# A change to a kernel

A Trainium2 kernel in raw Bass. Each change is traced through the code before it is run; then its result is given, and at the end why.

## The inputs

From the reference program:

~~~python
D_MODEL = 1024
BATCH = 1
SEQ = 256
DEPTH = 1
N_MEM = 256
SSD_EXPAND = 2
D_INNER = SSD_EXPAND * D_MODEL
SSD_HEAD_DIM = 64
SSD_HEADS = D_INNER // SSD_HEAD_DIM
SSD_GROUPS = 4
SSD_STATE = 128
CONV_WIDTH = 4
SSD_CHUNK = 128
XBC_DIM = D_INNER + 2 * SSD_GROUPS * SSD_STATE
MLA_HEADS = 16
QK_NOPE_DIM = 64
QK_ROPE_DIM = 32
QK_HEAD_DIM = QK_NOPE_DIM + QK_ROPE_DIM
V_HEAD_DIM = 64
Q_LORA_RANK = 384
KV_LORA_RANK = 256
ROPE_THETA = 10000.0
Q_BLOCK = 128
XA_HEADS = 4
XA_HEAD_DIM = D_MODEL // XA_HEADS
N_EXPERT_GROUPS = 4
EXPERTS_PER_GROUP = 8
N_EXPERTS = N_EXPERT_GROUPS * EXPERTS_PER_GROUP
TOP_K = 2
D_EXPERT = 256
RMS_EPS = 1e-6
IN_SPLITS = (D_INNER, XBC_DIM, SSD_HEADS, Q_LORA_RANK, KV_LORA_RANK, QK_ROPE_DIM, D_MODEL, D_MODEL)
IN_PROJ_DIM = D_INNER + XBC_DIM + SSD_HEADS + Q_LORA_RANK + KV_LORA_RANK + QK_ROPE_DIM + 2 * D_MODEL
PLE_DIM = 256
MIX_WIDTH = D_MODEL
HG_WIDTH = D_MODEL // 2
HG_HEADS = 4
HG_DK = HG_WIDTH // HG_HEADS
HG_CHUNK = 64
def setup_inputs(seed=0):
    out = dict(first_inputs(seed))
    for name, value in second_inputs(seed + 1).items():
        if name != "x":
            out[name + "_2"] = value
    return out
def setup_inputs(seed=0):
    import zlib
    import numpy as np
    out = dict(_drawn_inputs(seed))
    spreads = {}
    factors = {'ssd_norm': 3.183,
     'q_a_norm': 8.0,
     'kv_a_norm': 4.364,
     'norm_xattn': 5.792,
     'norm_mem': 3.575,
     'b_router_group': 22.523,
     'b_router_expert': 25.839,
     'hg_out_norm_2': 2.814,
     'norm_moe': 6.75,
     'sb_out_norm_2': 2.807}
    for name, (base, spread) in spreads.items():
        noise = np.random.default_rng([zlib.crc32(name.encode()), seed]).standard_normal(out[name].shape)
        drawn = base * np.exp(spread * noise) if base else spread * noise
        out[name] = jnp.asarray(drawn.astype(out[name].dtype))
    for name, factor in factors.items():
        out[name] = (out[name] * factor).astype(out[name].dtype)
    return out
~~~

## The kernel

This version passes the check below. Parts that the changes do not touch are left out, as marked.

~~~python
import itertools
import numpy as np
import concourse.bass as bass
from concourse import mybir
F32 = mybir.dt.float32
F32R = mybir.dt.float32r
I32 = mybir.dt.int32
U8 = mybir.dt.uint8
ALU = mybir.AluOpType
ACT = mybir.ActivationFunctionType
AX = mybir.AxisListType
KB = 1024
NEG = -1.0e30
EPS = 1e-6
NRAW = 4
PIECE = 2048
CAP = 32
LOGEXP, SILU, SIGM = "natural_log_exp_and_others", "silu_and_others", "sigmoid_and_others"
class Marks:
    def __init__(self, nc):
        self.nc, self.sems, self.count, self.value = nc, {}, {}, {}
# ... lines 22 to 25 left out
    def did(self, name, *label, by=1):
        self.count[name] = self.count.get(name, 0) + by
        if label:
            self.value[label] = name, self.count[name]
        return self.sem(name), by
    def at(self, *label):
# ... lines 32 to 35 left out
    def now(self, name):
        return self.sem(name), self.count.get(name, 0)
class Once:
    def __init__(self, e):
        self.e, self.done = e, {}
    def wait_ge(self, sem, n):
        if sem is None:
            assert isinstance(self.e, Idle), n
            return
        key = sem.name
        if self.done.get(key, 0) < n:
            self.done[key] = n
            self.e.wait_ge(sem, n)
# ... lines 49 to 62 left out
class Banks:
    def __init__(self, marks, tiles, name):
        self.marks, self.tiles, self.name = marks, tiles, name
# ... lines 66 to 68 left out
    def take(self, *use, among=(0, 1, 2, 3, 4, 5, 6, 7)):
# ... lines 70 to 72 left out
        n = self.uses.get(b, 0)
        self.uses[b] = n + 1
        self.of[use] = b
        self.marks.value["emptied", *use] = f"{self.name}{b}", n + 1
        return self.tiles[b], (self.marks.sem(f"{self.name}{b}"), n)
    def ps(self, *use):
        return self.tiles[self.of[use]]
    def emptied(self, *use):
        return self.marks.did(f"{self.name}{self.of[use]}")
def constants():
    p = np.arange(128)
    ident = np.eye(128, dtype=np.float32)
    qk = np.where(p[None, :] <= p[:, None], 0.0, NEG).astype(np.float32)
    sl = np.where(p[None, :] >= p[:, None], 0.0, NEG).astype(np.float32)
    st = np.where(p[None, :] > p[:, None], 0.0, NEG).astype(np.float32)
    tri = (p[:, None] >= p[None, :]).astype(np.float32)
    perm = np.zeros((128, 128), np.float32)
# ... lines 90 to 94 left out
    inv = (np.float32(10000.0) ** (-(np.arange(16, dtype=np.float32)) / np.float32(16))).astype(np.float32)
    extra = np.zeros((128, 128), np.float32)
    extra[:, 0] = inv[p % 16]
    extra[:, 1] = np.where(p % 32 < 16, -1.0, 1.0)
    extra[:, 8:40] = np.arange(32, dtype=np.float32)[None, :]
    extra[:, 40:72] = 32 - np.arange(32, dtype=np.float32)[None, :]
    cst = np.concatenate([ident, qk, sl, st, tri, perm, extra], axis=1)
    masks = np.zeros((128, 7, 128), np.float32)
# ... lines 103 to 106 left out
    reset = np.tile((np.arange(1024) % 64 != 0).astype(np.float32)[None, :], (128, 1))
    slots = np.concatenate([np.tile(np.arange(128, dtype=np.float32)[None, :], (128, 1)),
                            (128 * np.arange(16)[None, :] + p[:, None]).astype(np.float32)], axis=1)
    return {"c_slots": slots, "c_mat": cst, "c_masks": masks.reshape(128, 7 * 128).astype(np.uint8), "c_reset": reset}
# ... lines 111 to 113 left out
def turned(a):
    return a.T.reshape(-1, 128, a.shape[0]).transpose(1, 0, 2).reshape(128, -1)
def columns(a):
    return a.reshape(-1, 128).T
# ... lines 118 to 122 left out
def weights(I):
    parts = []
    def add(name, w, cols):
        kt = w.shape[0] // 128
        parts.append((name, kt, w[:, cols].reshape(kt, 128, -1).transpose(1, 0, 2).reshape(128, -1)))
    def several(name, w, c0, n, step=256):
        for c in range(c0, c0 + n, step):
            add(name, w, slice(c, c + step))
    w_in, w2, wgu, wdn = I["w_in"][0], I["w_in_2"][0], I["w_gate_up_2"][0], I["w_down_2"][0]
    add("dt", np.tile(w_in[:, 5120:5152], 4), slice(None))
# ... lines 133 to 135 left out
    add("ck", np.concatenate([w_in[:, 5664:5792], np.tile(w_in[:, 5792:5824], 4)], axis=1), slice(None))
    several("z", w_in, 0, 2048)
    several("gate_ssd", w_in, 5824, 1024)
    several("ssd_out", I["w_ssd_out"][0], 0, 1024, 128)
    for q in range(4):
        w = I["w_q_b"][0][:, 384 * q:384 * q + 384].reshape(3, 128, 4, 96).transpose(1, 0, 2, 3)
        nope, rope, swap = w[..., :64], w[..., 64:], np.concatenate([w[..., 80:], w[..., 64:80]], axis=-1)
        heads = [np.concatenate([rope, swap, nope] if h % 2 else [nope, rope, swap], axis=-1)[:, :, h] for h in range(4)]
        parts.append(("q_b", 3, np.stack(heads, axis=2).reshape(128, -1)))
    for q in range(2):
        w = I["w_kv_b"][0][:, 1024 * q:1024 * q + 1024].reshape(2, 128, 8, 2, 64).transpose(1, 0, 3, 2, 4)
        parts.append(("kv_b", 2, w.reshape(128, -1)))
    several("gate_mla", w_in, 6848, 1024)
    several("mla_out", I["w_mla_out"][0], 0, 1024)
    several("w_o", I["w_o"][0], 0, 1024)
    several("xk", I["w_xkv"][0], 0, 1024)
    several("xq", I["w_xq"][0], 0, 1024)
    several("xv", I["w_xkv"][0], 1024, 1024)
# ... lines 154 to 161 stand in the diff
    several("sk", w2, 2560, 512)
    several("hv", w2, 1024, 512)
    several("sv", w2, 3072, 512)
    several("hg", w2, 1536, 512)
    several("w_out2", I["w_out_2"][0], 0, 1024)
    for name, c in ffn_order():
        if name == "down":
            add("f_down", wdn[256 * c:256 * c + 256], slice(None))
        else:
            add("f_" + name, wgu, slice(256 * c, 256 * c + 256) if name == "gate" else slice(2816 + 256 * c, 3072 + 256 * c))
    add("ple_proj", I["ple_proj_2"][0], slice(None))
    several("ple_gate", I["ple_gate_2"][0], 0, 1024)
    return parts
def build(nc, I, out, parts, vectors):
    at = [(nc.sbuf_base + 63) // 64 * 64]
    def sb(name, shape, dt, offset=None):
        n = 1 if dt == U8 else 4
        for s in shape[1:]:
            n *= s
        if offset is None:
# ... lines 182 to 192 stand in the diff
    H = sb("H", [128, 8, 256], F32)
    t_at = at[0]
    T8, T8b = sb("T8", [128, 8, 256], F32), sb("T8b", [128, 8, 256], F32)
    cst_at = at[0]
    cst, ones = sb("cst", [128, 896], F32), sb("ones", [128, 128], F32)
    vec = sb("vec", [128, 256], F32)
    small = sb("small", [128, 64], F32)
    rs_at = at[0]
    rs, ru = sb("rs", [128, 512], F32), sb("ru", [128, 256], F32)
    cs_at = at[0]
    cs = sb("cs", [128, 2, 256], F32)
    sm_at = at[0]
    sm = sb("sm", [128, 64], F32)
    rbase = at[0]
    size = nc.sbuf_usable_end // 64 * 64 - rbase
    made = {}
    def R(name, shape, dt, offset):
        if name not in made:
            n = 4
            for s in shape[1:]:
                n *= s
            assert offset + n <= size, (name, offset + n, size)
            made[name] = sb(name, shape, dt, rbase + offset)
        return made[name]
    sums = nc.dram_tensor("sums", (32, 256), F32)
    psum = [nc.alloc_psum_tensor(f"ps{i}", [128, 512], F32) for i in range(8)]
    marks = Marks(nc)
    did, at_, now = marks.did, marks.at, marks.now
    bank, sbank, dbank, tbank, ebank = (Banks(marks, psum, n) for n in ("bank", "sbank", "dbank", "tbank", "ebank"))
# ... lines 222 to 225 left out
    dtb, alog, epsc, nea = small[:, 0:1], small[:, 1:2], small[:, 2:3], small[:, 3:4]
    dsk, brt, rcol, rcol8, rmoe = small[:, 4:20], small[:, 20:56], small[:, 56:58], small[:, 58:60], small[:, 60:62]
    pieces, place, offset = [], {}, 0
    for name, kt, n in parts:
        pieces.append((offset, kt, n // kt))
        place.setdefault(name, []).append(len(pieces) - 1)
        offset += 128 * n
    first = {name: p[0] for name, p in place.items()}
    moe0, moe1 = first["e_gate"], first["hz"]
# ... lines 235 to 256 stand in the diff
    def turn_of(i):
        return i if i < moe0 else i - moe1 + moe0
    for i in range(len(pieces)):
        home.append(stock[(i - moe0) % len(stock)] if plain(i) else ("raw", turn_of(i) % NRAW))
        since.append(held.get(home[i]))
        held[home[i]] = ("used" if plain(i) or i in unsplit else "split", i)
        split_since.append([])
        if not plain(i) and i not in unsplit:
            for x in ("whi", "wlo"):
# ... lines 266 to 271 stand in the diff
        return tuple(x[turn_of(i) % 3][:, 0:n].rearrange("p (a b) -> p a b", a=kt) for x in (hi, lo))
    def plain_of(i):
        return raw_of(i).rearrange("p (a b) -> p a b", a=pieces[i][1])
    col, vec_at, nvec = {}, {}, 0
    for name, n in vectors.items():
        vec_at[name] = nvec
        col[name] = vec[:, nvec:nvec + n]
        nvec += n
    final_pre = vec[:, nvec:nvec + 8]
    cw, cb = col["conv_w"], col["conv_b"]
# ... lines 282 to 296 left out
    G, G2 = R("G", [128, 8, 256], F32, 0), T8
    XCh, XCl = R("XCh", [128, 5, 256], F32R, 16 * KB), R("XCl", [128, 5, 256], F32R, 21 * KB)
    qn = R("qn", [128, 12, 256], F32, 26 * KB), R("qn3", [128, 4, 256], F32, 10 * KB)
    kn, V = (R("kn", [128, 8, 256], F32, 38 * KB), T8b), R("V", [128, 2, 1024], F32, 46 * KB)
# ... lines 301 to 306 left out
    memT = sb("memT", [128, 8, 256], F32, xu_at)
# ... lines 308 to 314 left out
    wr, lg = R("wr", [128, 8, 36], F32, 16 * KB), R("lg", [128, 2, 40], F32, 16 * KB + 1152)
# ... lines 316 to 318 left out
    pgrp, comb = sb("pgrp", [128, 8, 2, 2], F32, sm_at), sb("comb", [128, 2, 128], F32, cs_at)
    combT, posrow = sb("combT", [128, 256], F32, cs_at + KB), R("posrow", [128, 2, 256], F32, 74 * KB)
    slots, wsl = R("slots", [128, 144], F32, 72 * KB), R("wsl", [128, 16], F32, 72 * KB + 576)
    strict = R("strict", [128, 128], F32, 74 * KB)
    eq = [R("speq0", [128, 256], F32, 72 * KB + 640), sb("speq1", [128, 128], F32, cst_at + 5 * 512)]
    XT = sb("XT", [128, 2, 1024], F32, xu_at)
    Y = sb("Y", [128, 1024], F32, xu_at + 8 * KB)
    Xg = sb("Xg", [128, 8, 128], F32, xu_at + 12 * KB)
    Pg, shs = sb("Pg", [128, 2, 128], F32, rs_at), sb("sphs", [128, 256], F32, rs_at + KB)
    aT, PT = sb("aT", [128, 2, 128], F32, rs_at + 2 * KB), sb("PT_", [128, 256], F32, cst_at + 512)
    iota128, sid = slots[:, 0:128], slots[:, 128:144]
    T8d = sb("T8d", [128, 8, 256], F32, xu_at)
    dhs = [sb(f"moehs{j}", [128, 2, 256], F32, xu_at + (8 + 2 * j) * KB) for j in range(4)]
    reset, masks = R("reset", [128, 1024], F32, 70 * KB), sb("masks", [128, 896], U8, rbase + 75 * KB)
# ... lines 333 to 344 left out
    def sz_(g):
        return (T8, T8b)[g // 2][:, 4 * (g % 2):4 * (g % 2) + 4, :]
# ... lines 347 to 350 left out
    Zs = [six(T8), R("Z1", [128, 4, 384], F32, 28 * KB)[:, :, :]]
    Sps = [six(T8b), R("Sp1", [128, 4, 384], F32, 34 * KB)[:, :, :]]
# ... lines 353 to 370 left out
        for _ in range(n):
            pe.matmul(ps, ones[:, :], ones[:, :])
    def pe_program(pe):
# ... lines 374 to 401 left out
        def chunks_late(name, cs, xh, xl, kt, ready, late, between=None, lead=False):
# ... lines 403 to 446 left out
        def chunk_plain(i, x, ready, *use, among=(0, 1, 2, 3, 4, 5, 6, 7), ks=(0, 1, 2, 3, 4, 5, 6, 7), banks=ebank,
# ... lines 448 to 453 left out
            w.wait_ge(*at_("loaded", i))
# ... lines 455 to 469 left out
        def slim(i, ps):
            wt = plain_of(i)
            w.wait_ge(*at_("loaded", i))
# ... lines 473 to 476 left out
        ps, free = bank.take("dt")
        slim(first["dt"], ps[:, 0:256])
        ps, free = bank.take("n_mix", "ms")
        row_sum("n_mix", ps[:, 0:256], T8).then_inc(*did("norm_pe", "n_mix", "ms"))
# ... lines 481 to 483 left out
        ps, free = bank.take("dtk")
# ... lines 485 to 558 left out
        for _ in side:
# ... lines 560 to 573 left out
        for q in range(4):
# ... lines 575 to 577 left out
            w.wait_ge(*at_("n_qa", "lo", 0))
            for r in range(2):
# ... lines 580 to 583 left out
                for j in range(2):
                    f = slice(256 * r + 128 * j, 256 * r + 128 * j + 128)
# ... lines 586 to 590 left out
        for q in range(2):
            i = first["kv_b"] + q
            h, l = split_of(i)
            w.wait_ge(*at_("n_ckv", "lo", 0))
# ... lines 595 to 611 left out
        def mla_scores(g):
            ps0, free = bank.take("sc0", g)
            w.wait_ge(*free)
            pss = []
            for j in range(2):
                ps, free = bank.take("sc1", g, j)
                w.wait_ge(*free)
                pss.append(ps)
            w.wait_ge(*at_("mla", "k_rope"))
            w.wait_ge(*at_("emptied", "qn", g, 1))
            w.wait_ge(*at_("emptied", "kn", 1, 1))
            for hl in range(4):
                hd = 4 * g + hl
                q, k = q_heads(hd, 1)[:, 0, :], kn[hd % 2][:, hd // 2, :]
                t0 = pe.matmul(ps0[:, 128 * hl:128 * hl + 128], q[:, 0:128], k[:, 0:128])
                if hl == 3:
                    t0.then_inc(*did("mla_pe", "sc0", g))
                t1 = pe.matmul(pss[hl // 2][:, 256 * (hl % 2):256 * (hl % 2) + 256], q[:, 128:256], k)
            t1.then_inc(*did("mla_pe", "sc1", g))
        def mla_turn(g):
            pss = []
            for j in range(3):
                ps, free = bank.take("pT", g, j)
                w.wait_ge(*free)
                pss.append(ps)
# ... lines 637 to 649 left out
            for j in range(2):
                for r in range(2):
                    hl, o = 2 * j + r, 64 * r
                    hd = 4 * g + hl
                    pe.matmul(ps[o:o + 64, 256 * j:256 * j + 256], V[:, 0, 64 * hd:64 * hd + 64], PT0[:, hl, :], start=True, stop=False)
                    t = pe.matmul(ps[o:o + 64, 256 * j + 128:256 * j + 256], V[:, 1, 64 * hd:64 * hd + 64], PT1[:, hl, :], start=False, stop=True)
            t.then_inc(*did("mla_pe", "o", g))
        def gate_mla(c):
            chunk("gate_mla", c, XUh, XUl, 8, u_ready)
# ... lines 659 to 668 stand in the diff
        mla_turn(2)
        gate_mla(2)
        mla_values(2)
        gate_mla(3)
        mla_turn(3)
        chunks_late("mla_out", (0, 1), OAh, OAl, 8, lambda k: at_("emptied", "o", k // 2), 6, between=lambda: mla_values(3), lead=True)
        for c in range(2, 4):
            chunk("mla_out", c, OAh, OAl, 8, lambda k: at_("emptied", "o", k // 2))
        chunks_late("w_o", (0, 1), MXh, MXl, 8, lambda k: at_("mix", "lo", k // 2), 6)
        chunk("w_o", 2, MXh, MXl, 8, lambda k: at_("mix", "lo", k // 2))
        norm_sum("n_mem", 8)
        chunk("w_o", 3, MXh, MXl, 8, lambda k: at_("mix", "lo", k // 2), lead=True)
        for c in range(4):
            chunk("xk", c, MMh, MMl, 8, lambda k: at_("n_mem", "lo", k // 4), lead=c == 2)
            if c == 1:
                norm_sum("n_xattn", 8)
        for c in range(4):
            chunk("xq", c, XVh, XVl, 8, lambda k: at_("n_xattn", "lo", k // 4))
# ... lines 687 to 720 left out
        for c in range(4):
            chunk("xo", c, OXh, OXl, 8, lambda k: at_("emptied", "xo_h", k // 2), lead=c == 0)
        lg_ps, free = bank.take("lg")
        w.wait_ge(*free)
        w.wait_ge(*at_("dma", "router"))
        def logits(ks):
            for k in ks:
                w.wait_ge(*at_("n_moe", "x", k // 2))
                for j in range(2):
                    t = pe.matmul(lg_ps[:, 64 * j:64 * j + 36], T8b[:, k, 128 * j:128 * j + 128], wr[:, k, :],
# ... lines 731 to 733 left out
        ps, free = bank.take("n_moe", "ms")
        w.wait_ge(*free)
        w.wait_ge(*at_("n_moe", "acc"))
        for j in range(2):
            for h in range(2):
                t = pe.matmul(ps[:, 4 * j:4 * j + 4], T8[:, h, 128 * j:128 * j + 128], ones[:, 0:4], start=h == 0, stop=h == 1)
        t.then_inc(*did("norm_pe", "n_moe", "ms"))
        logits((6, 7)).then_inc(*did("route_pe", "lg_ps"))
        for q in range(2):
            for j in range(2):
                ps, free = bank.take("xtok", j, q)
                w.wait_ge(*free)
                for r in range(4):
                    t = pe.transpose(ps[:, 128 * r:128 * r + 128], T8b[:, 4 * q + r, 128 * j:128 * j + 128], ident)
                t.then_inc(*did("route_pe", "xtok", j, q))
        ps, free = bank.take("count")
        w.wait_ge(*free)
        constant_products(pe, ps[:, 64:192], 9)
        w.wait_ge(*at_("route", "sel"))
# ... lines 753 to 755 left out
        ps, free = bank.take("rank")
# ... lines 757 to 760 left out
        w.wait_ge(*at_("route", "flag"))
# ... lines 762 to 786 left out
        ps, free = ebank.take("rcol")
# ... lines 788 to 842 left out
        def stick_rem(g):
            Sp = Sps[g]
            w.wait_ge(*at_("sb", "sp", g))
# ... lines 846 to 852 left out
        def stick_out(g):
# ... lines 854 to 856 left out
            w.wait_ge(*at_("sb", "a", g))
# ... lines 858 to 900 left out
        ps, free = ebank.take("n_post1", "ms")
# ... lines 902 to 908 left out
        ps, free = ebank.take("ffn", "gate", 0, among=(0, 1, 2, 3))
# ... lines 910 to 924 left out
        def ffn_down(c):
# ... lines 926 to 930 left out
            w.wait_ge(*at_("ffn", "lo", c))
# ... lines 932 to 940 left out
        ps, free = ebank.take("n_ffn", "ms", among=(0, 1, 2, 3))
        w.wait_ge(*free)
        row_sum("n_ffn", ps[:, 0:256], T8).then_inc(*did("norm_pe", "n_ffn", "ms"))
# ... lines 944 to 951 left out
        w.wait_ge(*at_("pt", "lo"))
# ... lines 953 to 964 left out
        ps, free = ebank.take("n_post2", "ms", among=(4, 5, 6, 7))
        w.wait_ge(*free)
        row_sum("n_post2", ps[:, 0:256], T8).then_inc(*did("norm_pe", "n_post2", "ms"))
# ... lines 968 to 984 left out
    def pe_dense(pe, w):
        for use in routed:
            w.wait_ge(*at_("emptied", *use))
        ps, free = dbank.take("dcombT", among=(0, 1, 2, 3))
        w.wait_ge(*free)
        w.wait_ge(*at_("route", "comb"))
# ... lines 991 to 993 left out
        ps, free = dbank.take("rrow", among=(0, 1, 2, 3))
# ... lines 995 to 1001 left out
        for _, free in yb:
            w.wait_ge(*free)
        def up(n, e):
# ... lines 1005 to 1008 left out
            w.wait_ge(*at_("loaded", i))
# ... lines 1010 to 1013 left out
        def down(e):
            i = expert["down", e]
            x = plain_of(i)
            w.wait_ge(*at_("loaded", i))
# ... lines 1018 to 1035 left out
    def pe_sparse(pe, w):
        for use in routed:
            w.wait_ge(*at_("emptied", *use))
        def gather(g):
# ... lines 1040 to 1052 left out
            w.wait_ge(*at_("route", "comb"))
# ... lines 1054 to 1069 left out
        def up(g):
            ps, free = sbank.take("up", g, among=(0, 1))
            w.wait_ge(*free)
            for n, name in enumerate(("gate", "up")):
                for e in range(4 * g, 4 * g + 4):
                    w.wait_ge(*at_("loaded", expert[name, e]))
# ... lines 1076 to 1090 left out
        def down(g):
# ... lines 1092 to 1097 left out
            for e in range(4 * g, 4 * g + 4):
                w.wait_ge(*at_("loaded", expert["down", e]))
# ... lines 1100 to 1132 left out
    def pe_last(pe, w):
        w.wait_ge(*at_("last", "act"))
        w.wait_ge(*at_("last", "shs"))
        ps, free = tbank.take("turn", among=(0,))
# ... lines 1137 to 1141 left out
        for e in range(28, 32):
            w.wait_ge(*at_("loaded", expert["down", e]))
# ... lines 1144 to 1160 left out
    def act_program(act):
# ... lines 1162 to 1169 left out
        def ahead(last, stop):
            while state["split"] <= last and state["split"] < stop:
# ... lines 1172 to 1175 left out
                w.wait_ge(*at_("loaded", i))
# ... lines 1177 to 1181 left out
                copy(h[:, 0:n], r).then_inc(*did("w_hi", "hi", i))
        def upcoming(name, c, stop=moe0):
            ahead(first[name] + c + 2, stop)
        def norm(nm, src, nt, D, gain, src_at, free_at, ng=1, hs=None, banks=bank):
# ... lines 1186 to 1190 left out
            act.activation(T8[:, 0:m, :], src[:, 0:m, :], ACT.Square).then_inc(*did("norm_act", nm, "sq" if n % 2 == 0 else "squares"))
# ... lines 1192 to 1204 left out
            if hs is not None:
                for i, (k0, k1) in enumerate(cuts):
                    w.wait_ge(*at_(nm, "dst", i))
                    copy(hs[:, k0:k1, :], T8b[:, k0:k1, :]).then_inc(*did("norm_act", nm, "hi", i))
# ... lines 1209 to 1222 left out
        def upper_x(nm, c):
            f = slice(2 * c, 2 * c + 2)
            w.wait_ge(*at_(nm, "x", 2 * c + 1))
            copy(XUh[:, f, :], XP[:, f, :]).then_inc(*did("norm_act", nm, "hi", c))
# ... lines 1227 to 1229 left out
        act.dma_start(vec[:, 0:nvec], I["c_vec"]).then_inc(*did("vec", "dma", "vec", by=16))
        act.dma_start(small[:, :], I["c_small"]).then_inc(*did("const", "dma", "const", by=16))
# ... lines 1232 to 1238 left out
        for c in range(4):
            w.wait_ge(*at_("n_mix", "dst", c))
            copy(XUh[:, 2 * c:2 * c + 2, :], T8b[:, 2 * c:2 * c + 2, :]).then_inc(*did("norm_act", "n_mix", "hi", c))
        ahead(first["bc"], moe0)
        s1, s2, s3 = T8[:, 4, :], T8[:, 5, :], T8[:, 6, :]
        w.wait_ge(*at_("dt", "raw"))
# ... lines 1245 to 1256 left out
        late = []
# ... lines 1258 to 1322 left out
        def ya_upper(g):
            f = slice(4 * g, 4 * g + 4)
            w.wait_ge(*at_("n_ya", g, "dst"))
            w.wait_ge(*at_("y", 3, 3))
            copy(YAh[:, f, :], xs[:, f, :]).then_inc(*did("norm_act", "n_ya", "hi", g))
        side = ssd()
        for c in range(8):
# ... lines 1330 to 1332 left out
            evac((T8, T8b)[c // 4][:, 2 * c % 8:2 * c % 8 + 2, :], "z", c)
# ... lines 1334 to 1360 left out
        def low():
            yield from norm("n_qa", qa, 3, 384, col["q_a_norm"], ("emptied", "ck", 0), [("n_ya", "lo", 3)], hs=XCh)
            yield
            yield from norm("n_ckv", ckv, 2, 256, col["kv_a_norm"], ("emptied", "ck", 0), [("n_qa", "lo", 0)], hs=XCh[:, 3:5, :])
# ... lines 1365 to 1393 left out
        def turned_p(g):
            w.wait_ge(*at_("pT", g))
            if g:
                w.wait_ge(*at_("o", g - 1))
            for j in range(2):
                copy(PT0[:, 2 * j:2 * j + 2, :], halves(bank.ps("pT", g, j))).then_inc(*bank.emptied("pT", g, j))
            copy(PT1[:, :, :], halves(bank.ps("pT", g, 2), 4)).then_inc(*bank.emptied("pT", g, 2))
        def values(g):
            w.wait_ge(*at_("o", g))
            copy(OAh[:, 2 * g:2 * g + 2, :], halves(bank.ps("o", g))).then_inc(*did("mla_act", "mla", "oh", g))
        def gate_mla(c):
            upcoming("gate_mla", c)
# ... lines 1406 to 1417 stand in the diff
        gate_mla(2)
        values(2)
        gate_mla(3)
        turned_p(3)
        table(SIGM)
        w.wait_ge(*at_("emptied", "gate_mla", 3))
        act.activation(G2[:, :, :], G2[:, :, :], ACT.Sigmoid).then_inc(*did("mix_act", "mix", "sig2"))
        values(3)
        def mix_upper(c):
            w.wait_ge(*at_("mix", "sum", c))
            copy(MXh[:, 2 * c:2 * c + 2, :], G[:, 2 * c:2 * c + 2, :]).then_inc(*did("mix_act", "mix", "hi", c))
# ... lines 1429 to 1434 left out
        side = norm("n_mem", memT, 8, 1024, col["norm_mem"], ("dma", "mem"), [("mix", "lo", 3)], hs=MMh)
# ... lines 1436 to 1441 left out
        side = norm("n_xattn", H, 8, 1024, col["norm_xattn"], ("emptied", "w_o", 3), [("n_mem", "lo", 1)], hs=XVh)
# ... lines 1443 to 1473 left out
        for c in range(4):
            upcoming("xo", c)
            w.wait_ge(*at_("n_xattn", "lo", 1))
            w.wait_ge(*at_("emptied", "xo", c))
            square("n_moe", T8, H[:, 2 * c:2 * c + 2, :], c)
            if c < 3:
                for k in (2 * c, 2 * c + 1):
                    t = copy(T8b[:, k, :], H[:, k, :], scale=col["norm_moe"][:, k:k + 1])
# ... lines 1482 to 1489 left out
        for q in range(2):
            for j in range(2):
                w.wait_ge(*at_("xtok", j, q))
                copy(XT[:, j, 512 * q:512 * q + 512], bank.ps("xtok", j, q)[:, :], scale=rmoe[:, j:j + 1]).then_inc(*bank.emptied("xtok", j, q))
        w.wait_ge(*at_("route", "e_in"))
        e4 = rt[:, 32:40].rearrange("p (j n) -> p j n", j=2)
        act.activation(e4, e4, ACT.Exp).then_inc(*did("route_act", "route", "e"))
        w.wait_ge(*at_("route", "dl"))
        act.activation(rt[:, 14:16], rt[:, 10:12], ACT.Exp).then_inc(*did("route_act", "route", "w"))
        w.wait_ge(*at_("route", "flag"))
# ... lines 1500 to 1542 left out
        def chain(t):
            t.then_inc(*did("hg_act"))
            w.wait_ge(*now("hg_act"))
# ... lines 1546 to 1572 left out
        def soft_z(g):
# ... lines 1574 to 1579 left out
            act.activation(Sp, Sp, ACT.Ln, bias=1.0, scale=1.0).then_inc(*did("sb_act", "sb", "ln", g))
        def stick_a(g):
            w.wait_ge(*at_("emptied", "srem", 4 * g + 3))
            act.activation(Zs[g], Zs[g], ACT.Exp).then_inc(*did("sb_act", "sb", "a", g))
# ... lines 1584 to 1614 left out
        for nm, x, k0 in (("n_sb", "osb", 4), ("n_hg", "oh", 0)):
            for q in range(2):
                k = k0 + 2 * q
                w.wait_ge(*at_(x, q))
                act.activation(T8[:, k:k + 2, :], halves(ebank.ps(x, q)), ACT.Square).then_inc(*did("norm_act", nm, "squares"))
# ... lines 1620 to 1625 left out
        def upper_mix(i):
            w.wait_ge(*at_("mi", "x", 2 * i))
            w.wait_ge(*at_("mi", "x", 2 * i + 1))
            copy(MIh[:, 4 * i:4 * i + 4, :], T8b[:, 4 * i:4 * i + 4, :]).then_inc(*did("mi_act", "mi", "hi", i))
# ... lines 1630 to 1655 left out
        copy(PTh[:, :, :], pT[:, :, :]).then_inc(*did("ffn_act", "pt", "hi"))
# ... lines 1657 to 1660 left out
        def up_act(c):
# ... lines 1662 to 1664 left out
            copy(fah[c % 2][:, :, :], fhs[c % 2][:, :, :]).then_inc(*did("ffn_act", "ffn", "hi", c))
# ... lines 1666 to 1681 left out
        for c in range(4):
            w.wait_ge(*at_("post2", c))
            copy(XUh[:, 2 * c:2 * c + 2, :], H[:, 2 * c:2 * c + 2, :]).then_inc(*did("hx_act", "hx", "hi", c))
# ... lines 1685 to 1744 left out
    def dve_program(dve):
        w = Once(dve)
        state = {"split": 0}
        def ahead(last, stop):
            while state["split"] <= last and state["split"] < stop:
# ... lines 1750 to 1753 left out
                w.wait_ge(*at_("hi", i))
# ... lines 1755 to 1757 left out
        def upcoming(name, c, stop=moe0):
            ahead(first[name] + c + 2, stop)
        def rest(l, src, h):
            return dve.tensor_tensor(l, src, h.bitcast(F32), ALU.subtract)
        def norm(nm, src, nt, D, gain, dst, src_at, free_at, ng=1, hl=None):
# ... lines 1763 to 1767 left out
            if m2 < n:
                dve.tensor_tensor(T8[:, m2:n, :], src[:, m2:n, :], src[:, m2:n, :], ALU.mult).then_inc(*did("norm_dve", nm, "sq2"))
# ... lines 1770 to 1794 left out
            if hl is not None:
                for i, (k0, k1) in enumerate(cuts):
                    w.wait_ge(*at_(nm, "hi", i))
                    rest(hl[1][:, k0:k1, :], T8b[:, k0:k1, :], hl[0][:, k0:k1, :]).then_inc(*did("norm_dve", nm, "lo", i))
# ... lines 1799 to 1801 left out
        def lower_x(nm, c):
            f = slice(2 * c, 2 * c + 2)
            w.wait_ge(*at_(nm, "hi", c))
            rest(XUl[:, f, :], XP[:, f, :], XUh[:, f, :]).then_inc(*did("norm_dve", nm, "lo", c))
# ... lines 1806 to 1828 left out
        for c in range(4):
            f = slice(2 * c, 2 * c + 2)
            w.wait_ge(*at_("dma", "x", c))
            dve.tensor_tensor(T8[:, f, :], H[:, f, :], H[:, f, :], ALU.mult).then_inc(*did("norm_dve", "n_mix", "sq", c))
# ... lines 1833 to 1845 left out
        for c in range(4):
            f = slice(2 * c, 2 * c + 2)
            w.wait_ge(*at_("n_mix", "x", 2 * c + 1))
            dve.tensor_tensor(T8b[:, f, :], XP[:, f, :], ru2, ALU.mult).then_inc(*did("norm_dve", "n_mix", "dst", c))
# ... lines 1850 to 1853 left out
        dve.tensor_scalar(s1, s1, dtb, None, ALU.add).then_inc(*did("dt_dve", "dt", "raw"))
        for c in range(4):
            f = slice(2 * c, 2 * c + 2)
            w.wait_ge(*at_("n_mix", "hi", c))
            rest(XUl[:, f, :], T8b[:, f, :], XUh[:, f, :]).then_inc(*did("norm_dve", "n_mix", "lo", c))
# ... lines 1859 to 1866 left out
        w.wait_ge(*at_("dt", "raw"))
# ... lines 1868 to 1882 left out
        def chain(t, sem):
            t.then_inc(*did(sem))
            w.wait_ge(*now(sem))
# ... lines 1886 to 1956 left out
        def ya_lower(g):
            f = slice(4 * g, 4 * g + 4)
            w.wait_ge(*at_("n_ya", "hi", g))
            rest(YAl[:, f, :], xs[:, f, :], YAh[:, f, :]).then_inc(*did("norm_dve", "n_ya", "lo", g))
# ... lines 1961 to 2039 left out
        def low():
            yield from norm("n_qa", qa, 3, 384, col["q_a_norm"], T8b, ("emptied", "ck", 0), [], hl=(XCh, XCl))
            yield
            yield from norm("n_ckv", ckv, 2, 256, col["kv_a_norm"], T8b, ("emptied", "ck", 0), [], hl=(XCh[:, 3:5, :], XCl[:, 3:5, :]))
# ... lines 2044 to 2075 left out
        def scores(g):
            P0, s = Pm0s[g % 2], sm[:, 32 * (g % 2):32 * (g % 2) + 32]
            w.wait_ge(*at_("sc0", g))
            if g > 1:
                w.wait_ge(*at_("pT", g - 2))
            dve.scalar_tensor_tensor(out=P0[:, :, :], in0=halves(bank.ps("sc0", g), 4), scalar=SC, in1=nqk4,
                                     op0=ALU.mult, op1=ALU.add).then_inc(*bank.emptied("sc0", g))
            w.wait_ge(*at_("sc1", g))
            for j in range(2):
                v, P1 = halves(bank.ps("sc1", g, j)), Pm1s[g % 2][j]
                dve.tensor_scalar(P1[:, :, 0:128], v[:, :, 0:128], SC, None, ALU.mult)
                dve.scalar_tensor_tensor(out=P1[:, :, 128:256], in0=v[:, :, 128:256], scalar=SC,
                                         in1=n_qk.unsqueeze(1).broadcast_to([128, 2, 128]),
                                         op0=ALU.mult, op1=ALU.add).then_inc(*bank.emptied("sc1", g, j))
            w.wait_ge(*at_("emptied", "sc0", g))
            dve.tensor_reduce(s[:, 0:4], P0[:, :, :], AX.X, ALU.max)
            for j in range(2):
                w.wait_ge(*at_("emptied", "sc1", g, j))
                t = dve.tensor_reduce(s[:, 4 + 2 * j:6 + 2 * j], Pm1s[g % 2][j][:, :, :], AX.X, ALU.max)
            chain(t, "mla_dve")
            dve.tensor_scalar(s[:, 8:16], s[:, 0:8], -1.0, None, ALU.mult).then_inc(*did("mla_dve", "mla", "max", g))
        def divide(g):
            P0, s = Pm0s[g % 2], sm[:, 32 * (g % 2):32 * (g % 2) + 32]
            w.wait_ge(*at_("mla", "exp", g))
            chain(dve.reciprocal(s[:, 24:32], s[:, 16:24]), "mla_dve")
            dve.tensor_tensor(P0[:, :, :], P0[:, :, :], s[:, 24:28].unsqueeze(2).broadcast_to([128, 4, 128]), ALU.mult)
            for j in range(2):
                P1 = Pm1s[g % 2][j]
                t = dve.tensor_tensor(P1[:, :, :], P1[:, :, :], s[:, 28 + 2 * j:30 + 2 * j].unsqueeze(2).broadcast_to([128, 2, 256]), ALU.mult)
            t.then_inc(*did("mla_dve", "mla", "p", g))
        def values(g):
            w.wait_ge(*at_("mla", "oh", g))
            rest(OAl[:, 2 * g:2 * g + 2, :], halves(bank.ps("o", g)), OAh[:, 2 * g:2 * g + 2, :]).then_inc(*bank.emptied("o", g))
# ... lines 2109 to 2121 stand in the diff
        values(2)
        upcoming("gate_mla", 3)
        values(3)
        def mix_sum(c):
            f = slice(2 * c, 2 * c + 2)
            w.wait_ge(*at_("used", first["mla_out"] + c))
            w.wait_ge(*at_("mix", "sig2"))
            dve.tensor_tensor(G2[:, f, :], G2[:, f, :], halves(bank.ps("mla_out", c)), ALU.mult).then_inc(*bank.emptied("mla_out", c))
            w.wait_ge(*at_("emptied", "mla_out", c))
            dve.tensor_tensor(G[:, f, :], G[:, f, :], G2[:, f, :], ALU.add).then_inc(*did("mix_dve", "mix", "sum", c))
        def mix_lower(c):
            f = slice(2 * c, 2 * c + 2)
            w.wait_ge(*at_("mix", "hi", c))
            rest(MXl[:, f, :], G[:, f, :], MXh[:, f, :]).then_inc(*did("mix_dve", "mix", "lo", c))
# ... lines 2136 to 2150 left out
        side = norm("n_mem", memT, 8, 1024, col["norm_mem"], T8b, ("dma", "mem"), [], hl=(MMh, MMl))
# ... lines 2152 to 2161 left out
        side = norm("n_xattn", H, 8, 1024, col["norm_xattn"], T8b, ("emptied", "w_o", 3), [], hl=(XVh, XVl))
# ... lines 2163 to 2170 left out
        for j in range(2):
# ... lines 2172 to 2177 left out
            chain(dve.tensor_reduce(sj[:, 0:4], Px[j][:, :, :], AX.X, ALU.max), "xa_dve")
            dve.tensor_scalar(sj[:, 8:12], sj[:, 0:4], -1.0, None, ALU.mult).then_inc(*did("xa_dve", "xa", "max", j))
            w.wait_ge(*at_("xa", "exp", j))
            chain(dve.reciprocal(sj[:, 24:28], sj[:, 16:20]), "xa_dve")
# ... lines 2182 to 2190 left out
        dve.tensor_tensor(strict[:, :], ones[:, :], tri, ALU.subtract).then_inc(*did("route_dve", "route", "strict"))
        for c in range(4):
            upcoming("xo", c)
            residual("xo", c)
            if c == 3:
                w.wait_ge(*at_("emptied", "xo", 3))
                dve.tensor_tensor(T8b[:, 6:8, :], H[:, 6:8, :], col["norm_moe"][:, 6:8].unsqueeze(2).broadcast_to([128, 2, 256]),
                                  ALU.mult).then_inc(*did("norm_dve", "n_moe", "x", 3))
            if c:
                w.wait_ge(*at_("n_moe", "sq", 0))
                add_square("n_moe", T8, c)
# ... lines 2202 to 2228 left out
        dve.tensor_tensor(e4, gl, wide(gm, 4), ALU.subtract).then_inc(*did("route_dve", "route", "e_in"))
# ... lines 2230 to 2236 left out
        dve.tensor_tensor(dl, m2, m1, ALU.subtract).then_inc(*did("route_dve", "route", "dl"))
        first_of(ohs[:, :, 1, :], ea, m2, 32, s32)
        dve.tensor_tensor(sel[:, :, :], ohs[:, :, 0, :], ohs[:, :, 1, :], ALU.add).then_inc(*did("route_dve", "route", "sel"))
        dve.tensor_scalar(rk[:, 0, 32:40], iota[:, 0:8], -4.0 * CAP, None, ALU.mult).then_inc(*did("route_dve", "route", "below"))
        w.wait_ge(*at_("route", "e"))
# ... lines 2242 to 2245 left out
        dve.tensor_copy(flag[:, 0:1], rt[:, 253:254]).then_inc(*did("route_dve", "route", "flag"))
# ... lines 2247 to 2262 left out
        w.wait_ge(*at_("route", "w"))
# ... lines 2264 to 2269 left out
        dve.tensor_tensor(comb[:, :, 0:32], comb[:, :, 0:32], place2[:, :, 0, :], ALU.add).then_inc(*did("route_dve", "route", "comb"))
        dve.tensor_tensor(pgrp[:, :, :, :], comb[:, :, 32:34].unsqueeze(1).broadcast_to([128, 8, 2, 2]),
                          rk[:, 0, 32:40].unsqueeze(2).unsqueeze(3).broadcast_to([128, 8, 2, 2]), ALU.add).then_inc(*did("route_dve", "route", "free"))
        w.wait_ge(*at_("route", "flag"))
# ... lines 2274 to 2292 left out
        for i in range(2):
# ... lines 2294 to 2296 left out
            dve.tensor_tensor(T8[:, f, :], H[:, f, :], H[:, f, :], ALU.mult).then_inc(*did("norm_dve", "n_final", "sq"))
# ... lines 2298 to 2301 left out
        dve.tensor_tensor(T8[:, 0:4, :], T8[:, 0:4, :], T8[:, 4:8, :], ALU.add).then_inc(*did("norm_dve"))
        w.wait_ge(*now("norm_dve"))
        dve.tensor_tensor(T8[:, 0:2, :], T8[:, 0:2, :], T8[:, 2:4, :], ALU.add).then_inc(*did("norm_dve", "n_final", "acc"))
# ... lines 2305 to 2409 left out
        def stick_sp(g):
            w.wait_ge(*at_("sb", "ln", g))
            w.wait_ge(*at_("emptied", "sz", 4 * g + 3))
            dve.scalar_tensor_tensor(out=Sps[g], in0=Zs[g], scalar=0.0, in1=Sps[g], op0=ALU.max, op1=ALU.add).then_inc(*did("sb_dve", "sb", "sp", g))
# ... lines 2414 to 2466 left out
        for i in (2, 3):
            f = slice(2 * i, 2 * i + 2)
            dve.tensor_tensor(T8b[:, f, :], T8b[:, f, :], rs2, ALU.mult).then_inc(*did("mi_dve", "mi", "x", i))
        scaled(hg[:, 2:4, :], "hg", 1)
        def lower_mix(i):
            w.wait_ge(*at_("mi", "hi", i))
            rest(MIl[:, 4 * i:4 * i + 4, :], T8b[:, 4 * i:4 * i + 4, :], MIh[:, 4 * i:4 * i + 4, :]).then_inc(*did("mi_dve", "mi", "lo", i))
# ... lines 2474 to 2477 left out
        for i in (0, 1):
            f = slice(2 * i, 2 * i + 2)
            dve.tensor_tensor(T8b[:, f, :], T8b[:, f, :], rh2, ALU.mult).then_inc(*did("mi_dve"))
        w.wait_ge(*now("mi_dve"))
        for i in (0, 1):
            f = slice(2 * i, 2 * i + 2)
            w.wait_ge(*at_("mi", "silu", i))
            dve.tensor_tensor(T8b[:, f, :], T8b[:, f, :], hg[:, f, :], ALU.mult).then_inc(*did("mi_dve", "mi", "x", i))
# ... lines 2486 to 2507 left out
        w.wait_ge(*at_("pt", "hi"))
        rest(PTl[:, :, :], pT[:, :, :], PTh[:, :, :]).then_inc(*did("ffn_dve", "pt", "lo"))
        def gate_dve(c):
# ... lines 2511 to 2513 left out
            if c > 1:
                w.wait_ge(*at_("ffn", "lo", c - 2))
            dve.tensor_tensor(fhs[s][:, :, :], halves(ebank.ps("ffn", "gate", c)), ru2, ALU.mult).then_inc(*ebank.emptied("ffn", "gate", c))
        def up_dve(c):
# ... lines 2518 to 2521 left out
            w.wait_ge(*at_("ffn", "hi", c))
            w.wait_ge(*at_("emptied", "ffn", "up", c))
            rest(fal[s][:, :, :], fhs[s][:, :, :], fah[s][:, :, :]).then_inc(*did("ffn_dve", "ffn", "lo", c))
# ... lines 2525 to 2542 left out
        for c in range(4):
            f = slice(2 * c, 2 * c + 2)
            w.wait_ge(*at_("hx", "hi", c))
            rest(XUl[:, f, :], H[:, f, :], XUh[:, f, :]).then_inc(*did("ffn_dve", "hx", "lo", c))
# ... lines 2547 to 2579 left out
    def dve_sparse(dve, w):
# ... lines 2581 to 2589 left out
        w.wait_ge(*at_("route", "free"))
# ... lines 2591 to 2617 left out
    def pool_program(pool):
# ... lines 2619 to 2621 left out
        pool.dma_start(cst[:, :], I["c_mat"]).then_inc(*did("tables", by=16))
        pool.dma_start(posi[:, :], I["positions"].broadcast_to([128, 256])).then_inc(*did("tables", "dma", "tables", by=16))
        w.wait_ge(*at_("dt", "scan"))
        pool.dma_start(sums[:, :], acT[0:32, :]).then_inc(*did("sums", "dma", "sums", by=16))
        w.wait_ge(*at_("dma", "sums"))
        w.wait_ge(*at_("used", first["xs"]))
        def gate_y(g):
            f = slice(4 * g, 4 * g + 4)
# ... lines 2630 to 2632 left out
        for g in range(4):
# ... lines 2634 to 2640 left out
            pool.dma_start(acb[:, :, :], sums[8 * g:8 * g + 8, :].rearrange("h n -> (h n)").unsqueeze(0).broadcast_to([128, 2048]).rearrange(
                "p (h n) -> p h n", h=8)).then_inc(*did("acb", "dma", "acb", g, by=16))
        gate_y(2)
        w.wait_ge(*at_("mla", "rope"))
        w.wait_ge(*at_("n_ckv", "lo", 0))
# ... lines 2646 to 2648 left out
        w.wait_ge(*at_("used", first["gate_mla"] + 3))
        pool.dma_start(memT[:, :, :], I["c_mem"].rearrange("p (k n) -> p k n", k=8)).then_inc(*did("mem", "dma", "mem", by=16))
        w.wait_ge(*at_("used", first["xv"] + 3))
        pool.dma_start(wr[:, :, :], I["c_router"].rearrange("p (k n) -> p k n", k=8)).then_inc(*did("router", "dma", "router", by=16))
        w.wait_ge(*at_("xa_pT", 1, 1))
        pool.dma_start(slots[:, :], I["c_slots"]).then_inc(*did("slots", "dma", "slots", by=16))
        w.wait_ge(*at_("moe", "added", 3))
        pool.dma_start(masks[:, :], I["c_masks"]).then_inc(*did("reset", by=16))
        pool.dma_start(reset[:, :], I["c_reset"]).then_inc(*did("reset", "dma", "reset", by=16))
        w.wait_ge(*at_("emptied", "osb", 1))
        pool.dma_start(pT[:, :, :], I["c_p"].rearrange("p (k n) -> p k n", k=2)).then_inc(*did("p", "dma", "p", by=16))
    def sp_program(sp):
        w = Once(sp)
        def load(i):
            if since[i] is not None:
                w.wait_ge(*at_(*since[i]))
            o, kt, n = pieces[i]
            sp.dma_start(raw_of(i), I["c_weights"][o:o + 128 * kt * n].rearrange("(p n) -> p n", p=128)).then_inc(
                *did("%s%d" % home[i], "loaded", i, by=16))
        for c in range(4):
            f = slice(2 * c, 2 * c + 2)
            sp.dma_start(H[:, f, :], I["c_x"][:, 512 * c:512 * c + 512].rearrange("p (k n) -> p k n", k=2)).then_inc(
# ... lines 2671 to 2680 stand in the diff
            sp.dma_start(out[:, 512 * c:512 * c + 512].rearrange("p (k n) -> p k n", k=2), H[:, 2 * c:2 * c + 2, :]).then_inc(*did("out", by=16))
        for j in range(2):
            w.wait_ge(*at_("ple", "h", 3 + j))
            sp.dma_start(out[:, 1536 + 256 * j:1792 + 256 * j], H[:, 6 + j, :]).then_inc(*did("out", "dma", "out", by=16))
        w.wait_ge(*at_("dma", "out"))
    for program in (pe_program, act_program, dve_program, pool_program, sp_program):
        program(Idle())
    known = dict(marks.value)
    marks.count = {}
    for b in (bank, sbank, dbank, tbank, ebank):
        b.reset()
    with nc.Block() as block:
        @block.tensor
        def _(e):
            pe_program(e)
        @block.scalar
        def _(e):
            act_program(e)
        @block.vector
        def _(e):
            dve_program(e)
        @block.gpsimd
        def _(e):
            pool_program(e)
        @block.sync
        def _(e):
            sp_program(e)
    assert marks.value == known
def kernel(**inputs):
# ... lines 2710 to 2712 left out
    I = {k: np.asarray(v) for k, v in inputs.items()}
    parts = weights(I)
    small = np.zeros((128, 64), np.float32)
    small[:, 0], small[:, 1], small[:, 2] = np.tile(I["dt_bias"][0], 4), np.tile(I["a_log"][0], 4), EPS
    small[:, 4:20] = np.repeat(I["d_skip"][0].reshape(16, 2).T, 64, axis=0)
    small[:, 20:24], small[:, 24:56] = I["b_router_group"], I["b_router_expert"]
    arrays = {"c_weights": np.concatenate([a.ravel() for _, _, a in parts]), "c_small": small, "positions": I["positions"],
              "c_vec": np.concatenate([columns(I[n]) for n in VECTORS], axis=1), "c_x": turned(I["x"][0]),
              "c_mem": turned(I["mem"][0]), "c_p": turned(I["p_2"][0, 0]),
              "c_router": turned(np.concatenate([I["w_router_group"][0], I["w_router_expert"][0]], axis=1).T)}
    arrays.update(constants())
    arrays = {f"in_{k}": np.ascontiguousarray(v) for k, v in arrays.items()}
    aps = {k[3:]: nc.dram_tensor(k, a.shape, mybir.dt.from_np(a.dtype), kind="ExternalInput").ap() for k, a in arrays.items()}
    out = nc.dram_tensor("out_0", (128, 2048), F32, kind="ExternalOutput").ap()
    build(nc, aps, out, [(name, kt, a.shape[1]) for name, kt, a in parts], {n: I[n].size // 128 for n in VECTORS})
    r = run_bass_kernel_spmd(nc, [arrays], core_ids=[0])
    return r.results[0]["out_0"].reshape(128, 8, 256).transpose(2, 1, 0).reshape(1, 256, 1024)
~~~

## The check

Each version is built for the chip and then run in the instruction-level simulator with its race detector on. The run must end, and the outputs must be finite and agree with the reference within bounds. A version can fail by a data race, a semaphore race, a deadlock, NaN or inf, wrong values, a read of memory that it has not written, or a refusal by the build. The simulator fills memory that was never written with NaN and refuses most reads of bytes that still belong to an earlier tile.

## Change 1, to the kernel above

~~~diff
--- before.py
+++ after.py
@@ -154,8 +154,12 @@
     several("xo", I["w_xo"][0], 0, 1024)
     for g in range(8):
         for name in ("gate", "up", "down"):
-            for e in range(4 * g, 4 * g + 4):
+            for e in range(4 * g, 4 * g + 4, 2):
                 add("e_" + name, I["w_exp_" + name][0, e], slice(None))
+                add("e_" + name, I["w_exp_" + name][0, e + 1], slice(None))
+                both = np.concatenate([a for _, _, a in parts[-2:]], axis=1)
+                for j in range(2):
+                    parts[j - 2] = parts[j - 2][:2] + (both[64 * j:64 * j + 64].reshape(128, -1),)
     several("hz", w2, 512, 512)
     several("hq", w2, 0, 512)
     several("sq", w2, 2048, 512)
@@ -182,11 +186,14 @@
             offset = at[0]
             at[0] += (n + 63) // 64 * 64
         return nc.alloc_sbuf_tensor_at(name, shape, dt, offset=offset)
+    extra_at = at[0]
     extra = [sb(f"extra{i}", [128, PIECE], F32) for i in range(2)]
     raw = [sb(f"raw{i}", [128, PIECE], F32) for i in range(NRAW)]
     spare_at = at[0]
-    hi = [sb(f"whi{i}", [128, PIECE], F32R) for i in range(3)]
-    lo = [sb(f"wlo{i}", [128, PIECE], F32R) for i in range(3)]
+    hi, lo = [], []
+    for i in range(3):
+        hi.append(sb(f"whi{i}", [128, PIECE], F32R))
+        lo.append(sb(f"wlo{i}", [128, PIECE], F32R))
     lb, flag = sb("lb", [128, 32], F32), sb("flag", [128, 4], I32)
     xu_at = at[0]
     XUh, XUl = sb("XUh", [128, 8, 256], F32R), sb("XUl", [128, 8, 256], F32R)
@@ -235,22 +242,20 @@
     expert = {(n, e): i for n in ("gate", "up", "down") for e, i in enumerate(place["e_" + n])}
     ffn = {(n, c): i for n in ("gate", "up", "down") for c, i in enumerate(place["f_" + n])}
     unsplit = set(range(first["bc"])) | {first["hz"], first["w_out2"], ffn["gate", 0], first["ple_gate"]}
-    stock = [("extra", 0), ("extra", 1)]
-    stock += [("raw", (moe0 + j) % NRAW) for j in range(2)] + [("wr", j) for j in (3, 4, 0, 1, 2, 5)]
-    stock += [("raw", (moe0 + j) % NRAW) for j in (2, 3)] + [(x, (moe0 + j) % 3) for j in range(3) for x in ("whi", "wlo")]
-    stock += [("wr", 6), ("wr", 8), ("T8", 0), ("T8b", 0), ("wr", 7)]
+    assert moe0 % 2 == 0 and NRAW == 4
+    halves_of = {("extra", 0): extra_at, ("raw", moe0 % 4): extra_at + (2 + moe0 % 4) * 8 * KB, ("wr", 0): rbase + 24 * KB, ("wr", 2): rbase + 40 * KB,
+                 ("wr", 4): rbase + 56 * KB, ("raw", (moe0 + 2) % 4): extra_at + (2 + (moe0 + 2) % 4) * 8 * KB}
+    halves_of.update({("whi", (moe0 + j) % 3): spare_at + 16 * KB * ((moe0 + j) % 3) for j in range(3)})
+    halves_of.update({("wr", 8): rbase, ("T8", 0): t_at})
+    other = {"whi": lambda j: ("wlo", j), "T8": lambda j: ("T8b", j), "wr": lambda j: ("wr", 6 if j == 8 else j + 1)}
+    stock, twin = [], {}
+    for h in halves_of:
+        stock += [h, other.get(h[0], lambda j: (h[0], j + 1))(h[1])]
+        twin[h] = sb(f"twin_{h[0]}{h[1]}", [128, 2 * PIECE], F32, halves_of[h])
     spare = {("raw", j): raw[j] for j in range(NRAW)}
-    spare.update({("extra", j): extra[j] for j in range(2)})
-    spare.update({("wr", j): R(f"wr{j}", [128, PIECE], F32, (24 + 8 * j) * KB) for j in range(6)})
-    spare["wr", 8], spare["T8b", 0] = R("wr8", [128, PIECE], F32, 0), T8b[:, :, :].rearrange("p a n -> p (a n)")
-    spare["wr", 7] = R("wr7", [128, PIECE], F32, 16 * KB)
-    spare["wr", 6], spare["T8", 0] = R("wr6", [128, PIECE], F32, 8 * KB), T8[:, :, :].rearrange("p a n -> p (a n)")
-    for j in range(3):
-        spare["whi", j] = sb(f"xhi{j}", [128, PIECE], F32, spare_at + j * 8 * KB)
-        spare["wlo", j] = sb(f"xlo{j}", [128, PIECE], F32, spare_at + (j + 3) * 8 * KB)
     held = {("wr", 0): ("used", first["xv"] + 3), ("wr", 1): ("xa_pT", 1, 1), ("wr", 2): ("xa_o", 3), ("wr", 3): ("xa_sc", 1),
             ("wr", 4): ("xa_sc", 1), ("wr", 5): ("xa_o", 3), ("wr", 6): ("used", first["xo"] + 3), ("T8", 0): ("n_moe", "ms"),
-            ("wr", 7): ("route", "free"), ("wr", 8): ("used", first["xo"] + 3), ("T8b", 0): ("xtok", 1, 1)}
+            ("wr", 8): ("used", first["xo"] + 3), ("T8b", 0): ("xtok", 1, 1)}
     home, since, split_since = [], [], []
     def plain(i):
         return moe0 <= i < moe1
@@ -266,6 +271,9 @@
                 split_since[i].append(held.get((x, turn_of(i) % 3)))
                 held[x, turn_of(i) % 3] = "used", i
     def raw_of(i):
+        if plain(i):
+            j = (i - moe0) % 2
+            return twin[home[i - j]][:, PIECE * j:PIECE * j + PIECE]
         return spare[home[i]][:, 0:pieces[i][1] * pieces[i][2]]
     def split_of(i):
         kt, n = pieces[i][1], pieces[i][1] * pieces[i][2]
@@ -659,10 +667,10 @@
         mla_scores(0)
         mla_scores(1)
         gate_mla(0)
+        mla_scores(2)
         mla_turn(0)
-        mla_scores(2)
+        gate_mla(1)
         mla_values(0)
-        gate_mla(1)
         mla_turn(1)
         mla_scores(3)
         mla_values(1)
@@ -1406,12 +1414,12 @@
             evac(G2[:, 2 * c:2 * c + 2, :], "gate_mla", c)
         soft(0)
         soft(1)
+        turned_p(0)
         gate_mla(0)
-        turned_p(0)
         soft(2)
         values(0)
+        turned_p(1)
         gate_mla(1)
-        turned_p(1)
         values(1)
         turned_p(2)
         soft(3)
@@ -2109,13 +2117,13 @@
         scores(0)
         scores(1)
         divide(0)
-        upcoming("gate_mla", 0)
         divide(1)
         scores(2)
+        upcoming("gate_mla", 0)
+        divide(2)
         values(0)
+        scores(3)
         upcoming("gate_mla", 1)
-        divide(2)
-        scores(3)
         values(1)
         divide(3)
         upcoming("gate_mla", 2)
@@ -2671,10 +2679,25 @@
                 *did(f"x{c}", "dma", "x", c, by=16))
             if c == 0:
                 load(0)
+        def load_two(i):
+            for j in (i, i + 1):
+                if since[j] is not None:
+                    w.wait_ge(*at_(*since[j]))
+            o = pieces[i][0]
+            sp.dma_start(twin[home[i]][:, :], I["c_weights"][o:o + 2 * 128 * PIECE].rearrange("(p n) -> p n", p=128)).then_inc(
+                *did("%s%d" % home[i], "loaded", i, by=16))
+            marks.value["loaded", i + 1] = marks.value["loaded", i]
         for i in (1, 3, 2):
             load(i)
         late = first["xo"] + 2
-        for i in itertools.chain(range(4, late), (moe0, moe0 + 1), range(late, moe0), range(moe0 + 2, len(pieces))):
+        for i in range(4, late):
+            load(i)
+        load_two(moe0)
+        for i in range(late, moe0):
+            load(i)
+        for i in range(moe0 + 2, moe1, 2):
+            load_two(i)
+        for i in range(moe1, len(pieces)):
             load(i)
         for c in range(3):
             w.wait_ge(*at_("ple", "h", c))
~~~

### Trace

1. Hunks in diff order.
- `weights`: each expert pair's two [128, 2048] arrays are joined to [128, 4096] and cut into two 64-row halves, reshaped to (128, 2048).
- Allocation: `extra_at` is recorded. `hi`/`lo` become whi0, wlo0, whi1, wlo1, whi2, wlo2.
- `stock`: 23 slots become 22, as 11 pairs with a 16 KiB `twin` each. `wr7` and its `held` entry go.
- `raw_of`: plain pieces read a half of a twin.
- PE: `mla_scores(2)` moves before `mla_turn(0)`, and `gate_mla(1)` before `mla_values(0)`.
- ACT: `turned_p(0)` and `turned_p(1)` move before `gate_mla(0)` and `gate_mla(1)`.
- DVE: `scores(2)`, `divide(2)`, `values(0)`, `scores(3)` and the `upcoming` calls are permuted.
- SP: `load_two` moves a pair with one DMA on the first slot's semaphore.

2. Does the repacked DRAM match the load? `both` is (128, 4096). `both[0:64].reshape(128, -1)` and `both[64:128].reshape(128, -1)` are consecutive flat halves of it, and `c_weights` ravels and concatenates them, so the 524288 elements from `pieces[i][0]` are `both` in row order. `load_two` reads `o:o + 2 * 128 * PIECE` as p=128 rows of 4096. Row p holds expert e in columns 0..2047 and e+1 in 2048..4095, and `raw_of` takes `PIECE * j` with j the parity. `parts[j - 2]` names parts[-2], then parts[-1], and `both` is formed before either is overwritten. Gate/up (kt 8, 256) and down (kt 2, 1024) are each 2048 columns wide. The values agree.

3. Does `assert moe0 % 2 == 0` hold? Printed pieces before `e_gate`: dt 1, ck 1, z 8, gate_ssd 4, ssd_out 8, q_b 4, kv_b 2, then gate_mla, mla_out, w_o, xk, xq, xv, xo at 4 each = 28; total 56. Lines 133 to 135 are left out. The columns not otherwise named are 2048..5120 (12 pieces of 256) and 5152..5664 (2 pieces of 256), which suggests 70. Then moe0 % 4 = 2 and moe0 % 3 = 1. A base of 2 or 0 keeps j+1 within raw 0..3.

4. Do the twins cover their slots? extra0 is at `extra_at`, extra1 8 KiB on, raw0 at +16 KiB. ("raw", 2) is at `extra_at + 4*8 KB` = raw2, then raw3; ("raw", 0) is at +16 KB, then raw1. whi j is at `spare_at + 16 KB * j` with wlo j next, matching the interleaved allocation. wr0, wr2 and wr4 are at 24, 40 and 56 KB, ending at 72 KB. wr8 at `rbase` covers 0..8 KB and then 8..16 KB, the old wr6; `other` gives 6 for j == 8. T8 at `t_at` is followed by T8b. Every size is a multiple of 64 bytes, so no padding separates the members. `home[i - j]` is an even stock index, always a key of `twin`. The `wr7` bytes simply stop being loaded.

5. Could a wait be lost by reordering the first loads? `load_two` waits on `since[j]` for both members before the DMA. The old SP order met `xa_sc` 1 (wr3) before loading wr0. Now wr0 comes first, but its pair also waits `xa_pT`, 1, 1, which follows the softmax of score group 1. wr2/wr3 wait `xa_o` 3 and `xa_sc` 1; wr4/wr5 the same two. wr8/wr6 wait `used xo+3`; T8/T8b wait `n_moe ms` and `xtok 1 1`. Each member keeps its own event.

6. Semaphores of the pair loads. One increment of 16 goes on `home[i]`, and `marks.value["loaded", i + 1]` copies the pair's value in both passes, so the final `known` comparison holds. A second pair's DMA on that semaphore needs `used` of both earlier pieces, and PE reaches those only after its `loaded` waits. The Trainium skill's DMA page warns that two DMAs in flight on one semaphore can fill each other's count; here they never overlap. After the experts, single loads on raw3 use semaphore raw3 and wait on `used` of the odd piece. Splits into whi/wlo wait on held entries of both.

7. Does a ring of 22 starve PE? Piece k waits on k-22. If up(g+1) precedes down(g), the pair ending at 12g+19 waits on 12g-4 and 12g-3, both in down(g-1). The old 23 waited on 12g-4, the same group. First trip: pieces 0..21 wait only on `held`. Last: 92..95 wait on 70..73, in groups 5 and 6. The PE loop bodies are left out, but only a schedule two groups ahead would fail, and at 23 slots it would already wait on piece 12g+8 of down(g).

8. The last downs (92..95) now sit in wr0..wr3 instead of extra/raw. Is that region overwritten before `pe_last` reads? The printed DMA of `reset` (70 to 74 KB) touches wr5 only and waits `moe added 3`; wr5's last piece is index 75. Printed users such as Z1 and Sp1 belong to the later layer, which consumes the expert output. Other writers are not printed.

9. Attention reorder: can it deadlock? Lines 70 to 72 hide the bank choice; rotation is assumed, relative to sc0's first bank. sc0 takes 0,1,2; sc1 3,4,5; gate0 6; sc2 7,0,1; turn0 2,3,4; gate1 5; o0 6; turn1 7,0,1; sc3 2,3,4; o1 5; turn2 6,7,0.
- sc2 needs DVE `scores(0)`; turn0 needs `scores(1)` and `divide(0)`. DVE runs both before `scores(2)`.
- ACT `turned_p(0)` needs PE turn0, which follows gate0 and sc2, neither waiting on later ACT work.
- DVE `scores(2)` waits `pT` 0, issued by PE right after sc2.
- o0 takes bank 6, emptied by ACT `gate_mla(0)`, which follows `turned_p(0)`.

10. Does gate0 need the moved `upcoming("gate_mla", 0)`? That call reaches `first + 0 + 2`, piece gate_mla+2. A kv_b call with c = 1 reaches gate_mla+1, but those lines are left out. With that pattern gate0 and gate1 are already split, and gate2's low part, from DVE after `scores(2)`, precedes PE gate2. Without it, gate0 would wait on DVE behind sc2; this is the one unseen dependence.

11. The rest of the cycle. ACT `soft(2)` needs `scores(2)`; DVE `divide(2)` needs `soft(2)`; `values(0)` needs ACT `values(0)`, which needs o0. sc3 needs banks emptied by `turned_p(0)`. o1 needs bank 5 from ACT `gate_mla(1)`, which follows `turned_p(1)`; that needs only turn1. turn2 needs `divide(2)`, o0 emptied by DVE `values(0)`, and `turned_p(1)`. `soft(3)` needs `scores(3)`; `divide(3)` follows. turn3 needs `divide(3)`, ahead on DVE of `values(2)`. The chain ends.

12. Data in the reorder. P0 and `sm` alternate by g % 2; `scores(2)` and `scores(3)` overwrite after `pT` g-2. PT0/PT1 are rewritten only after `o` g-1, inside `turned_p`. Among the new DVE neighbours, `divide(1)` then `scores(2)` and `values(0)` then `scores(3)` use different slots or are separated by PE waits.

13. No fault is established. The riskiest new access is the single DMA over two slots, closed by the loop over `(i, i + 1)` waiting on `since[j]`. Remaining risk lies in the hidden `upcoming` calls and bank choice. The version is expected to pass.

Verdict before the run: it passes the check (chance of passing: 82 in 100).

### Result

The version passed the check.

## Why change 1 passed

A near version read memory that it had not written, or went out of bounds:

~~~text
RuntimeError: Attempt to read data for sbuf tensor extra0_49 (id: 6) accessed memory that's potentially conflicting with
  - twin_extra0_76 (line 188, 
~~~

From that version to this one:

~~~diff
--- before.py
+++ after.py
@@ -254,15 +254,7 @@
         twin[h] = sb(f"twin_{h[0]}{h[1]}", [128, 2 * PIECE], F32, halves_of[h])
     spare = {("raw", j): raw[j] for j in range(NRAW)}
-    spare.update({("extra", j): extra[j] for j in range(2)})
-    spare.update({("wr", j): R(f"wr{j}", [128, PIECE], F32, (24 + 8 * j) * KB) for j in range(6)})
-    spare["wr", 8], spare["T8b", 0] = R("wr8", [128, PIECE], F32, 0), T8b[:, :, :].rearrange("p a n -> p (a n)")
-    spare["wr", 7] = R("wr7", [128, PIECE], F32, 16 * KB)
-    spare["wr", 6], spare["T8", 0] = R("wr6", [128, PIECE], F32, 8 * KB), T8[:, :, :].rearrange("p a n -> p (a n)")
-    for j in range(3):
-        spare["whi", j] = sb(f"xhi{j}", [128, PIECE], F32, spare_at + 2 * j * 8 * KB)
-        spare["wlo", j] = sb(f"xlo{j}", [128, PIECE], F32, spare_at + (2 * j + 1) * 8 * KB)
     held = {("wr", 0): ("used", first["xv"] + 3), ("wr", 1): ("xa_pT", 1, 1), ("wr", 2): ("xa_o", 3), ("wr", 3): ("xa_sc", 1),
             ("wr", 4): ("xa_sc", 1), ("wr", 5): ("xa_o", 3), ("wr", 6): ("used", first["xo"] + 3), ("T8", 0): ("n_moe", "ms"),
-            ("wr", 7): ("route", "free"), ("wr", 8): ("used", first["xo"] + 3), ("T8b", 0): ("xtok", 1, 1)}
+            ("wr", 8): ("used", first["xo"] + 3), ("T8b", 0): ("xtok", 1, 1)}
     home, since, split_since = [], [], []
     def plain(i):
@@ -280,4 +272,7 @@
                 held[x, turn_of(i) % 3] = "used", i
     def raw_of(i):
+        if plain(i):
+            j = (i - moe0) % 2
+            return twin[home[i - j]][:, PIECE * j:PIECE * j + PIECE]
         return spare[home[i]][:, 0:pieces[i][1] * pieces[i][2]]
     def split_of(i):
~~~

The easiest place to break is the name under which expert weights are read back. `load_two` writes a pair through `twin[home[i]][:, :]`, laid over the old slots. `raw_of` now answers plain pieces with `twin[home[i - j]][:, PIECE * j:PIECE * j + PIECE]`, so `plain_of` reads the same tensor that the DMA wrote.

The near version lacked that branch. Its `raw_of` fell through to `spare[home[i]]`, there `extra[0]`, and the run stopped: a read of "sbuf tensor extra0_49" touched memory "potentially conflicting with" `twin_extra0_76`. The message names the pair. The deciding rule, that bytes are read under the tensor that holds them, comes from the message and the stated check. For a piece in `extra0` the address and column range are the same in both versions, so only the name differed.

Split pieces after `moe1` still use `spare["raw", j]`, but `load(i)` first writes `raw_of(i)` under that name.

Order holds too: `load_two` waits `since[j]` for both members before its DMA, and `marks.value["loaded", i + 1]` gives the odd piece the pair's event. A simulator pass settles nothing about a chip.

The trace in hindsight. The forecast was right. Steps 2 and 4 to 6 decided it: layout, slot cover, both waits, shared event. Step 1 says that plain pieces read a half of a twin and step 2 quotes the `raw_of` slice, but no step says that a read under the old names would be refused, the risk that the near run shows.

Step 11, "that needs only turn1", is false: `turned_p` also has `if g: w.wait_ge(*at_("o", g - 1))`, so `turned_p(1)` needs o0 as well; PE issues o0 before turn1. Step 12 lists "`divide(1)` then `scores(2)`" among new neighbours; they were adjacent already. `values(0)` then `scores(3)` is new.

Steps 3, 5, 7, 8, 9 and 10 lean on left-out lines. Step 10 calls DVE's `upcoming` "the one unseen dependence", which is one too few: ACT's `upcoming("gate_mla", c)` stands inside ACT's `gate_mla(c)`, and `gate_mla(0)` now follows `turned_p(0)`, so gate0's high part also had to be split by an earlier, hidden call. The pass settles step 10's doubt, the hidden `upcoming` before gate0, as no hang in the simulator.

To carry over. When one DMA fills two slots through a new tensor laid over old ones, check that the readers use that new tensor too, not the old names for the same bytes, and that the DMA waits for the last users of both slots.
